# A change to a kernel

A Trainium2 kernel in Tile. Each change is traced through the code before it is run; then its result is given, and at the end why.

## The inputs

From the reference program:

~~~python
D_MODEL = 1024
BATCH = 1
SEQ = 1024
DEPTH = 2
HEAD_DIM = 64
N_GROUPS = 4
GROUP_WIDTH = D_MODEL // N_GROUPS
N_GROUP_HEADS = GROUP_WIDTH // HEAD_DIM
N_IN_SLICES = 13
D_IN = N_IN_SLICES * GROUP_WIDTH
D_FF = 4 * D_MODEL
CONV_WIDTH = 4
RG_LRU_C = 8.0
RET_CHUNK = 128
HGRN_CHUNK = 64
SB_BLOCK = 128
ROPE_BASE = 10000.0
LN_EPS = 1e-5
NORM_EPS = 1e-6
GATE_FLOOR = 1e-30
DEEPNORM_ALPHA = (2 * DEPTH) ** 0.25
DEEPNORM_BETA = (8 * DEPTH) ** -0.25
kernel_name = "hybrid_rglru_retention_stickbreak_hgrn2"
_drawn_inputs = setup_inputs
def setup_inputs(seed: int = 0) -> dict:
    key = jax.random.key(seed)
    ks = jax.random.split(key, 24)
    f32 = jnp.float32
    nrm = lambda k, shape, s: jax.random.normal(k, shape, f32) * s
    lam_u = jax.random.uniform(ks[10], (DEPTH, GROUP_WIDTH), f32, minval=0.9, maxval=0.999)
    lam_p = lam_u ** (1.0 / RG_LRU_C)
    return {
        "x": jax.random.normal(ks[0], (BATCH, SEQ, D_MODEL), f32),
        "ln_in_g": 1.0 + nrm(ks[1], (D_MODEL,), 0.02),
        "ln_in_b": nrm(ks[2], (D_MODEL,), 0.02),
        "w_in": nrm(ks[3], (DEPTH, D_MODEL, D_IN), D_MODEL ** -0.5),
        "conv_w": nrm(ks[4], (DEPTH, CONV_WIDTH, GROUP_WIDTH), CONV_WIDTH ** -0.5),
        "conv_b": nrm(ks[5], (DEPTH, GROUP_WIDTH), 0.02),
        "rg_wa": nrm(ks[6], (DEPTH, N_GROUP_HEADS, HEAD_DIM, HEAD_DIM), HEAD_DIM ** -0.5),
        "rg_ba": nrm(ks[7], (DEPTH, N_GROUP_HEADS, HEAD_DIM), 0.1),
        "rg_wx": nrm(ks[8], (DEPTH, N_GROUP_HEADS, HEAD_DIM, HEAD_DIM), HEAD_DIM ** -0.5),
        "rg_bx": nrm(ks[9], (DEPTH, N_GROUP_HEADS, HEAD_DIM), 0.1),
        "rg_lambda": jnp.log(lam_p) - jnp.log1p(-lam_p),
        "ret_norm_g": 1.0 + nrm(ks[11], (DEPTH, GROUP_WIDTH), 0.02),
        "hgrn_lb_logits": nrm(ks[12], (DEPTH, GROUP_WIDTH), 0.5),
        "hgrn_norm_g": 1.0 + nrm(ks[13], (DEPTH, GROUP_WIDTH), 0.02),
        "w_out": nrm(ks[14], (DEPTH, D_MODEL, D_MODEL), D_MODEL ** -0.5 * DEEPNORM_BETA),
        "ln1_g": 1.0 + nrm(ks[15], (DEPTH, D_MODEL), 0.02),
        "ln1_b": nrm(ks[16], (DEPTH, D_MODEL), 0.02),
        "w_up": nrm(ks[17], (DEPTH, D_MODEL, D_FF), D_MODEL ** -0.5),
        "w_down": nrm(ks[18], (DEPTH, D_FF, D_MODEL), D_FF ** -0.5 * DEEPNORM_BETA),
        "ln2_g": 1.0 + nrm(ks[19], (DEPTH, D_MODEL), 0.02),
        "ln2_b": nrm(ks[20], (DEPTH, D_MODEL), 0.02),
    }
def setup_inputs(seed=0):
    import zlib
    import numpy as np
    out = dict(_drawn_inputs(seed))
    spreads = {}
    factors = {'conv_b': 3.026, 'rg_ba': 8.0, 'rg_bx': 8.0, 'ret_norm_g': 8.0, 'hgrn_norm_g': 8.0}
    for name, (base, spread) in spreads.items():
        noise = np.random.default_rng([zlib.crc32(name.encode()), seed]).standard_normal(out[name].shape)
        drawn = base * np.exp(spread * noise) if base else spread * noise
        out[name] = __import__('jax').numpy.asarray(drawn.astype(out[name].dtype))
    for name, factor in factors.items():
        out[name] = (out[name] * factor).astype(out[name].dtype)
    return out
~~~

## The kernel

This version passes the check below.

~~~python
from contextlib import ExitStack, nullcontext
import numpy as np
import concourse.bass as bass
import concourse.tile as tile
from concourse import mybir
from concourse._compat import with_exitstack
F32 = mybir.dt.float32
F32R = mybir.dt.float32r
BF16 = mybir.dt.bfloat16
U8 = mybir.dt.uint8
I32 = mybir.dt.int32
AF = mybir.ActivationFunctionType
ALU = mybir.AluOpType
AX = mybir.AxisListType
P = 128
S = 1024
DM = 1024
DEPTH = 2
KT = DM // P
NT = S // P
GW = 256
NH = 4
DH = 64
DFF = 4096
LN_EPS = 1e-5
NORM_EPS = 1e-6
GATE_FLOOR = 1e-30
ALPHA = (2 * DEPTH) ** 0.25
LEVELS = (1, 2, 4, 8, 16, 32)
NRAW, NW, NM, NZ = 2, 5, 11, 12
NPG, NPS, NPT, NPO = 3, 2, 2, 1
(A_X, A_G, R_Q, R_K, R_V, R_G, S_Q, S_K, S_V, D_Q, D_F, D_V, D_G) = range(13)
R_CW, R_CB, R_BA, R_BX, R_LAM, R_RG, R_HG, R_LB, N_ROWS = 0, 16, 20, 24, 28, 32, 36, 40, 44
@with_exitstack
def trunk_kernel(ctx, tc, x, ln_in_g, ln_in_b, w_in, conv_w, conv_b, rg_wa, rg_ba, rg_wx, rg_bx, rg_lambda,
                 ret_norm_g, hgrn_lb_logits, hgrn_norm_g, w_out, ln1_g, ln1_b, w_up, w_down, ln2_g, ln2_b,
                 c_ident, c_neg16, c_lmask, c_diag, c_decay, c_rot, c_gam, out, dbg=None):
    nc = tc.nc
    V, A, T = nc.vector, nc.scalar, nc.tensor
    cpool = ctx.enter_context(tc.tile_pool(name="const", bufs=1))
    big = ctx.enter_context(tc.tile_pool(name="big", bufs=1))
    mid = ctx.enter_context(tc.tile_pool(name="mid", bufs=1))
    sm = ctx.enter_context(tc.tile_pool(name="small", bufs=8))
    pg = ctx.enter_context(tc.tile_pool(name="pg", bufs=NPG, space=bass.MemoryType.PSUM))
    pm = ctx.enter_context(tc.tile_pool(name="pm", bufs=1, space=bass.MemoryType.PSUM))
    dpool = ctx.enter_context(tc.tile_pool(name="spill", bufs=1, space=bass.MemoryType.DRAM))
    RES1, RES2 = nc.gpsimd, nc.gpsimd
    def t_act(dt, shape, nm):
        return big.tile(shape, dt, tag="act", name=nm, bufs=8)
    def t_raw(nm):
        return big.tile([P, 1024], F32, tag="wraw", name=nm, bufs=NRAW)
    def t_w(nm):
        return big.tile([P, 1024], F32R, tag="w", name=nm, bufs=2 * NW)
    def t_z(shape, nm, dt=F32):
        return big.tile(shape, dt, tag="z", name=nm, bufs=NZ)
    def t_u(dt, shape, nm):
        return big.tile(shape, dt, tag="u", name=nm, bufs=4)
    def t_m(shape, nm):
        return mid.tile(shape, F32, tag="m", name=nm, bufs=NM)
    def t_s(shape, nm):
        return sm.tile(shape, F32, tag="s", name=nm, bufs=10)
    def p_g():
        return pg.tile([P, 512], F32, tag="g", name="pg")
    def p_s():
        return pm.tile([P, 512], F32, tag="s", name="ps", bufs=NPS)
    def p_t():
        return pm.tile([P, 512], F32, tag="t", name="pt", bufs=NPT)
    def p_o():
        return pm.tile([P, 512], F32, tag="o", name="po", bufs=NPO)
    def weave(*gens):
        gens = list(gens)
        while gens:
            gens = [g for g in gens if next(g, g) is not g]
    def boost():
        return tc.high_priority()
    K = {}
    K["eps"] = cpool.tile([P, 1], F32, name="eps")
    V.memset(K["eps"], LN_EPS)
    A.activation(t_s([P, 1], "warm"), K["eps"], AF.Sqrt)
    def bcast_rows(vec):
        t = t_z([P, DM], "lnp")
        nc.sync.dma_start(out=t, in_=vec.rearrange("(o d) -> o d", o=1).to_broadcast([P, DM]))
        return t
    def rsqrt_small(var, scale, eps, n, nm):
        ve = t_s([P, n], nm + "ve")
        V.tensor_scalar(out=ve, in0=var, scalar1=scale, scalar2=eps, op0=ALU.mult, op1=ALU.add)
        r, t = t_s([P, n], nm + "r"), t_s([P, n], nm + "t")
        V.tensor_scalar(out=r.bitcast(I32), in0=ve.bitcast(I32), scalar1=1, scalar2=None, op0=ALU.logical_shift_right)
        V.tensor_scalar(out=r.bitcast(I32), in0=r.bitcast(I32), scalar1=-1.0, scalar2=float(0x5F3759DF),
                        op0=ALU.mult, op1=ALU.add)
        for _ in range(3):
            V.tensor_tensor(out=t, in0=r, in1=r, op=ALU.mult)
            V.scalar_tensor_tensor(out=t, in0=t, scalar=-0.5, in1=ve, op0=ALU.mult, op1=ALU.mult)
            V.scalar_tensor_tensor(out=r, in0=t, scalar=1.5, in1=r, op0=ALU.add, op1=ALU.mult)
        return r
    def ln_stats(zs):
        n = len(zs)
        st, mv = t_s([P, n, 2, 6], "lnst"), t_s([P, n, 2], "lnmv")
        for i, z in enumerate(zs):
            for j in range(2):
                V.bn_stats(out=st[:, i, j, :], in_=z[:, 512 * j:512 * j + 512])
            V.bn_aggr(out=mv[:, i, :], in_=st[:, i].rearrange("p a b -> p (a b)"))
        var = mv[:, :, 1]
        ve, r, t = t_s([P, n], "lnve"), t_s([P, n], "lnr"), t_s([P, n], "lnt")
        A.activation(r, var, AF.Sqrt, bias=K["eps"])
        V.tensor_scalar(out=ve, in0=var, scalar1=LN_EPS, scalar2=-0.5, op0=ALU.add, op1=ALU.mult)
        V.reciprocal(out=r, in_=r)
        V.tensor_tensor(out=t, in0=r, in1=r, op=ALU.mult)
        V.tensor_tensor(out=t, in0=t, in1=ve, op=ALU.mult)
        V.scalar_tensor_tensor(out=r, in0=t, scalar=1.5, in1=r, op0=ALU.add, op1=ALU.mult)
        return mv[:, :, 0], r
    def ln_unit(zs):
        mean, r = ln_stats(zs)
        for i, z in enumerate(zs):
            V.tensor_scalar(out=z, in0=z, scalar1=mean[:, i:i + 1], scalar2=r[:, i:i + 1], op0=ALU.subtract,
                            op1=ALU.mult)
    def ln_full(z, gb, bb, dst):
        mean, r = ln_stats([z])
        for i in range(2):
            c = slice(512 * i, 512 * i + 512)
            V.scalar_tensor_tensor(out=z[:, c], in0=z[:, c], scalar=mean, in1=gb[:, c], op0=ALU.subtract, op1=ALU.mult)
            V.scalar_tensor_tensor(out=z[:, c], in0=z[:, c], scalar=r, in1=bb[:, c], op0=ALU.mult, op1=ALU.add)
            nc.sync.dma_start(out=dst[:, c], in_=z[:, c])
    class Act:
        def __init__(self, nm):
            self.hi = [[None] * 2 for _ in range(2)]
            self.lo = [[None] * 2 for _ in range(2)]
            self.nm = nm
        def alloc(self, half, g):
            if self.hi[half][g] is None:
                self.hi[half][g] = t_act(F32R, [P, 4, 512], f"{self.nm}h{half}{g}")
                self.lo[half][g] = t_act(F32R, [P, 4, 512], f"{self.nm}l{half}{g}")
            return self.hi[half][g], self.lo[half][g]
        def get(self, which, kt, half):
            return (self.hi if which == 0 else self.lo)[half][kt // 4][:, kt % 4, :]
    def to_act(act, zs, pr, which, hi_on_act):
        half, o = pr // 2, (pr % 2) * 2 * P
        lc = K["lnc"]
        for g in range(4):
            pt = p_t().rearrange("p (k c) -> p k c", k=2)
            h32 = t_m([P, 2, 2 * P], "h32")
            for j in range(2):
                k = 2 * g + j
                for i in range(2):
                    T.transpose(pt[:, j, i * P:(i + 1) * P], zs[i][:, k * P:(k + 1) * P], ident)
                c = 16 * which + k
                A.activation(h32[:, j, :], pt[:, j, :], AF.Identity, scale=lc[:, c:c + 1], bias=lc[:, c + 8:c + 9])
            hi, lo = act.alloc(half, g // 2)
            ks = slice(2 * (g % 2), 2 * (g % 2) + 2)
            hs, ls = hi[:, ks, o:o + 2 * P], lo[:, ks, o:o + 2 * P]
            if hi_on_act:
                A.activation(hs, h32, AF.Copy)
            else:
                V.tensor_copy(hs, h32)
            V.tensor_tensor(out=ls, in0=h32, in1=hs.bitcast(F32), op=ALU.subtract)
    def split_w(raw, nm):
        hi, lo = t_w(nm + "h"), t_w(nm + "l")
        with boost():
            A.activation(hi, raw, AF.Copy)
            V.tensor_tensor(out=lo, in0=raw, in1=hi.bitcast(F32), op=ALU.subtract)
        return hi, lo
    def load_cols(w, cols, nm):
        parts = []
        for g in range(2):
            raw = t_raw(nm)
            rv = raw.rearrange("p (k c) -> p k c", k=4)
            o = 0
            for c0, n in cols:
                nc.sync.dma_start(out=rv[:, :, o:o + n],
                                  in_=w[512 * g:512 * g + 512, c0:c0 + n].rearrange("(k p) c -> p k c", p=P))
                o += n
            hi, lo = [t.rearrange("p (k c) -> p k c", k=4) for t in split_w(raw, nm)]
            parts += [(hi[:, k, :], lo[:, k, :]) for k in range(4)]
        return parts
    def load_rows(w, r0, nm):
        raw = t_raw(nm)
        nc.sync.dma_start(out=raw, in_=w[r0:r0 + P, :])
        return split_w(raw, nm)
    def mm3(ps, pairs):
        n = len(pairs)
        for i, ((ah, al), (bh, bl)) in enumerate(pairs):
            T.matmul(ps, ah, bh, start=(i == 0), stop=False)
            T.matmul(ps, ah, bl, start=False, stop=False)
            T.matmul(ps, al, bh, start=False, stop=(i == n - 1))
    def gemm_cm(w, mt, act, half):
        ps = p_g()
        c = slice(mt * P, mt * P + P)
        mm3(ps, [((w[k][0][:, c], w[k][1][:, c]), (act.get(0, k, half), act.get(1, k, half))) for k in range(KT)])
        return ps
    def gemm_tm(ps, w, act, nt):
        half, t = nt // 4, slice((nt % 4) * P, (nt % 4) * P + P)
        mm3(ps, [((act.get(0, k, half)[:, t], act.get(1, k, half)[:, t]), w[k])
                 for k in range(KT)])
    def gemm_tm_pair(w, act, pr):
        ps = p_g().rearrange("p (t c) -> p t c", t=2)
        for i in range(2):
            gemm_tm(ps[:, i, :], w, act, 2 * pr + i)
        return ps
    def rows_to_cols(col, rows):
        n = rows.shape[0]
        pt = p_t()
        T.transpose(pt[:, :n], rows, ident[:n, :n])
        V.tensor_copy(col, pt[:, :n])
    def load_ln_params():
        rows = t_m([16 * 4, P], "lnrow")
        for i, ap in enumerate((ln_in_g, ln_in_b, ln1_g[0], ln1_b[0], ln2_g[0], ln2_b[0], ln1_g[1], ln1_b[1])):
            nc.scalar.dma_start(out=rows[8 * i:8 * i + 8, :], in_=ap.rearrange("(k p) -> k p", p=P))
        K["lnc"] = cpool.tile([P, 64], F32, name="lnc")
        rows_to_cols(K["lnc"], rows)
    def load_params():
        rows = t_m([N_ROWS, P], "prow")
        for r0, ap in ((R_CW, conv_w.rearrange("l w (k p) -> (l w k) p", p=P)),
                       (R_CB, conv_b.rearrange("l (k p) -> (l k) p", p=P)),
                       (R_BA, rg_ba.rearrange("l (k h) j -> (l k) (h j)", h=2)),
                       (R_BX, rg_bx.rearrange("l (k h) j -> (l k) (h j)", h=2)),
                       (R_LAM, rg_lambda.rearrange("l (k p) -> (l k) p", p=P)),
                       (R_RG, ret_norm_g.rearrange("l (k p) -> (l k) p", p=P)),
                       (R_HG, hgrn_norm_g.rearrange("l (k p) -> (l k) p", p=P)),
                       (R_LB, hgrn_lb_logits.rearrange("l (k p) -> (l k) p", p=P))):
            nc.scalar.dma_start(out=rows[r0:r0 + ap.shape[0], :], in_=ap)
        col = cpool.tile([P, N_ROWS], F32, name="pcol")
        rows_to_cols(col, rows)
        lam = col[:, R_LAM:R_LAM + 4]
        cf = cpool.tile([P, 2, 4], F32, name="cf")
        e = t_s([P, 4], "e")
        A.activation(e, lam, AF.Abs)
        A.activation(e, e, AF.Exp, scale=-1.0)
        V.tensor_scalar(out=e, in0=e, scalar1=1.0, scalar2=None, op0=ALU.add)
        A.activation(e, e, AF.Ln)
        V.scalar_tensor_tensor(out=e, in0=lam, scalar=0.0, in1=e, op0=ALU.min, op1=ALU.subtract)
        V.tensor_scalar(out=cf[:, 0, :], in0=e, scalar1=8.0, scalar2=0.0, op0=ALU.mult, op1=ALU.min)
        V.tensor_scalar(out=cf[:, 1, :], in0=cf[:, 0, :], scalar1=-1.0, scalar2=None, op0=ALU.mult)
        lg = col[:, R_LB:R_LB + 4].rearrange("p (l k) -> p l k", l=2)
        mx = t_s([P, 2], "mx")
        V.tensor_tensor(out=mx, in0=lg[:, 0, :], in1=lg[:, 1, :], op=ALU.max)
        ex = t_s([P, 2, 2], "ex")
        for l in range(2):
            V.tensor_tensor(out=ex[:, l, :], in0=lg[:, l, :], in1=mx, op=ALU.subtract)
        A.activation(ex, ex, AF.Exp)
        sme = t_s([P, 2], "sme")
        V.tensor_tensor(out=sme, in0=ex[:, 0, :], in1=ex[:, 1, :], op=ALU.add)
        V.reciprocal(out=sme, in_=sme)
        for l in range(2):
            V.tensor_tensor(out=ex[:, l, :], in0=ex[:, l, :], in1=sme, op=ALU.mult)
        lb = cpool.tile([P, 2, 2, 2], F32, name="lb")
        V.tensor_tensor(out=lb[:, 0, 0, :], in0=ex[:, 0, :], in1=ex[:, 0, :], op=ALU.subtract)
        V.tensor_tensor(out=lb[:, 0, 1, :], in0=ex[:, 0, :], in1=ex[:, 1, :], op=ALU.add)
        V.tensor_tensor(out=lb[:, 0, 1, :], in0=lb[:, 0, 1, :], in1=ex[:, 0, :], op=ALU.subtract)
        V.tensor_scalar(out=lb[:, 1], in0=lb[:, 0], scalar1=-1.0, scalar2=1.0, op0=ALU.mult, op1=ALU.add)
        return col, cf, lb
    def seg(s, kt=None):
        return [(s * GW, GW)] if kt is None else [(s * GW + kt * P, P)]
    def mixer_d(l, act, wv):
        sg, lbc = K["col"], K["lb"]
        vt = [t_z([P, 8, 2, DH], f"dv{h}") for h in range(2)]
        gt = [t_z([P, 8, 2, DH], f"dg{h}") for h in range(2)]
        def proj_qf(hp):
            w = load_cols(w_in[l], seg(D_Q, hp) + seg(D_F, hp), "wd")
            q, k, f = [], [], []
            oml, lb_ = lbc[:, 1, l, hp:hp + 1], lbc[:, 0, l, hp:hp + 1]
            for half in range(2):
                pq = gemm_cm(w, 0, act, half)
                qt = t_m([P, 512], "dq")
                A.activation(qt, pq, AF.Copy)
                pf = gemm_cm(w, 1, act, half)
                kt_, ft = t_m([P, 512], "dk"), t_m([P, 512], "df")
                A.activation(kt_, pf, AF.Sigmoid, scale=-1.0)
                A.activation(ft, pf, AF.Sigmoid)
                V.tensor_scalar(out=kt_, in0=kt_, scalar1=oml, scalar2=None, op0=ALU.mult)
                V.tensor_scalar(out=ft, in0=ft, scalar1=oml, scalar2=lb_, op0=ALU.mult, op1=ALU.add)
                V.tensor_scalar(out=ft, in0=ft, scalar1=GATE_FLOOR, scalar2=1.0, op0=ALU.max, op1=ALU.min)
                q.append(qt), k.append(kt_), f.append(ft)
            return q, k, f
        def spread(dst, ps, pr, fn):
            pv = ps.rearrange("p t (hp h e) -> p t hp h e", hp=2, h=2)
            c0 = 4 * (pr % 2)
            dv = dst[pr // 2][:, c0:c0 + 4].rearrange("p (t par) hp e -> p t par hp e", par=2)
            for par in range(2):
                for h in range(2):
                    fn(dv[DH * h:DH * h + DH, :, par], pv[DH * par:DH * par + DH, :, :, h, :])
        def proj_v():
            w = wv or load_cols(w_in[l], seg(D_V), "wd")
            for pr in range(4):
                spread(vt, gemm_tm_pair(w, act, pr), pr, lambda d, s_: A.activation(d, s_, AF.Copy))
        def silu(d, s_):
            A.activation(d, s_, AF.Sigmoid)
            V.tensor_tensor(out=d, in0=s_, in1=d, op=ALU.mult)
        def proj_g():
            w = load_cols(w_in[l], seg(D_G), "wd")
            for pr in range(4):
                spread(gt, gemm_tm_pair(w, act, pr), pr, silu)
        def unit(hp, half, q, k, f, state):
            at = t_m([P, 8, DH], "dat")
            t64 = t_s([P, 8], "dt64")
            v = vt[half][:, :, hp, :]
            hr = [slice(0, DH), slice(DH, P)]
            def pairs():
                for c in range(8):
                    for h in range(2):
                        yield c, hr[h], slice(c * DH, (c + 1) * DH)
            def scores():
                ps = p_s().rearrange("p (c t) -> p c t", c=8)
                for c, r, cs in pairs():
                    T.matmul(ps[r, c, :], k[r, cs], q[r, cs], start=True, stop=True)
                return ps
            ps = scores()
            V.tensor_tensor(out=at, in0=ps, in1=K["diag"].unsqueeze(1).to_broadcast([P, 8, DH]), op=ALU.mult)
            V.tensor_tensor(out=q, in0=q, in1=f, op=ALU.mult)
            yield
            tot = f
            for i, m in enumerate(LEVELS):
                ps = scores()
                V.copy_predicated(at, K["lmask"][:, i, :].unsqueeze(1).to_broadcast([P, 8, DH]), ps)
                n = 512 // (2 * m)
                tv = tot.rearrange("p (n two) -> p n two", two=2)
                qv = q.rearrange("p (n two m) -> p n two m", two=2, m=m)
                kv = k.rearrange("p (n two m) -> p n two m", two=2, m=m)
                V.tensor_tensor(out=qv[:, :, 1, :], in0=qv[:, :, 1, :],
                                in1=tv[:, :, 0:1].to_broadcast([P, n, m]), op=ALU.mult)
                V.tensor_tensor(out=kv[:, :, 0, :], in0=kv[:, :, 0, :],
                                in1=tv[:, :, 1:2].to_broadcast([P, n, m]), op=ALU.mult)
                tot = f[:, :n] if n > 8 else t64
                V.tensor_tensor(out=tot, in0=tv[:, :, 0], in1=tv[:, :, 1], op=ALU.mult)
                yield
            pt = p_t().rearrange("p (c d) -> p c d", c=8)
            for c, r, cs in pairs():
                T.matmul(pt[r, c, :], k[r, cs], ident[r, r], start=True, stop=True)
            km = k.rearrange("p (c d) -> p c d", c=8)
            A.activation(km, pt, AF.Copy)
            yield
            pk = p_t().rearrange("p (c e) -> p c e", c=8)
            for c, r, cs in pairs():
                T.matmul(pk[r, c, :], km[r, c, :], v[r, c, :], start=True, stop=True)
            st = f.rearrange("p (c e) -> p c e", c=8)
            if half == 0:
                V.memset(st[:, 0, :], 0.0)
                s_out = sm.tile([P, DH], F32, tag="dso", name="dso", bufs=2)
                state.append(s_out)
            else:
                V.tensor_copy(st[:, 0, :], state[0])
                s_out = None
            for c in range(8):
                d = st[:, c + 1, :] if c < 7 else s_out
                if d is not None:
                    V.scalar_tensor_tensor(out=d, in0=st[:, c, :], scalar=tot[:, c:c + 1], in1=pk[:, c, :],
                                           op0=ALU.mult, op1=ALU.add)
            yield
            po = p_o().rearrange("p (c e) -> p c e", c=8)
            for c, r, cs in pairs():
                T.matmul(po[r, c, :], at[r, c, :], v[r, c, :], start=True, stop=False)
                T.matmul(po[r, c, :], q[r, cs], st[r, c, :], start=False, stop=True)
            yield
            ym = at
            A.activation(ym, po, AF.Square)
            ms = t_s([P, 8], "dms")
            V.tensor_reduce(out=ms, in_=ym, axis=AX.X, op=ALU.add)
            r = rsqrt_small(ms, 1.0 / DH, NORM_EPS, 8, "dn")
            V.tensor_tensor(out=ym, in0=po, in1=r.unsqueeze(2).to_broadcast([P, 8, DH]), op=ALU.mult)
            V.tensor_tensor(out=ym, in0=ym, in1=gt[half][:, :, hp, :], op=ALU.mult)
            yield
            pt = p_t()
            for c, r, cs in pairs():
                T.matmul(pt[r, cs], ym[r, c, :], ident[r, r], start=True, stop=True)
            A.activation(y[:, hp, half * 512:half * 512 + 512], pt, AF.Identity,
                         scale=sg[:, R_HG + 2 * l + hp:R_HG + 2 * l + hp + 1])
        y = t_u(F32, [P, 2, S], "yd")
        proj_v()
        proj_g()
        for hp in range(2):
            q, k, f = proj_qf(hp)
            with boost():
                state = []
                weave(*[unit(hp, h, q[h], k[h], f[h], state) for h in range(2)])
        return y
    def mixer_c(l, act):
        vt = t_u(F32, [P, 8, 256], "cv")
        def proj_v():
            w = load_cols(w_in[l], seg(S_V), "wc")
            for pr in range(4):
                A.activation(vt[:, 2 * pr:2 * pr + 2, :], gemm_tm_pair(w, act, pr), AF.Copy)
        def proj_qk(hp):
            w = load_cols(w_in[l], seg(S_Q, hp) + seg(S_K, hp), "wc")
            q, k = [[t_z([P, S], f"c{n}{h}", F32R) for h in range(2)] for n in "qk"]
            kl = t_z([P, S], "ckl", F32R)
            hr = [slice(0, DH), slice(DH, P)]
            for half in range(2):
                s = slice(half * 512, half * 512 + 512)
                ps = gemm_cm(w, 0, act, half)
                for h in range(2):
                    A.activation(q[h][hr[h], s], ps[hr[h], :], AF.Copy)
                    V.tensor_tensor(out=q[h][hr[1 - h], s], in0=ps[hr[h], :], in1=q[h][hr[h], s].bitcast(F32),
                                    op=ALU.subtract)
                ps = gemm_cm(w, 1, act, half)
                for h in range(2):
                    A.activation(k[h][hr[h], s], ps[hr[h], :], AF.Copy)
                    A.activation(k[h][hr[1 - h], s], ps[hr[h], :], AF.Copy)
                    V.tensor_tensor(out=kl[hr[h], s], in0=ps[hr[h], :], in1=k[h][hr[h], s].bitcast(F32),
                                    op=ALU.subtract)
            return q, k + [kl]
        def block(hp, nb, q, k, po):
            L = (nb + 1) * P
            segs = [(0, L)] if L <= 512 else [(512, L), (0, 512)]
            carry = [None, None]
            for (k0, k1) in segs:
                wd = k1 - k0
                n = wd // P
                diag = k1 == L
                wts = []
                for par in range(2):
                    hr = slice(DH * par, DH * par + DH)
                    pz = p_s()
                    qb = q[par][:, nb * P:(nb + 1) * P]
                    T.matmul(pz[:, :wd], qb, k[par][:, k0:k1], start=True, stop=False)
                    T.matmul(pz[:, :wd], qb[hr], k[2][hr, k0:k1], start=False, stop=not diag)
                    if diag:
                        T.matmul(pz[:, wd - P:wd], K["ident16"], K["neg16"], start=False, stop=True)
                    a, s = t_m([P, 512], "ca"), t_m([P, 512], "cs")
                    A.activation(a[:, :wd], pz[:, :wd], AF.Sigmoid, scale=-0.125)
                    A.activation(s[:, :wd], pz[:, :wd], AF.Sigmoid, scale=0.125)
                    V.tensor_tensor_scan(out=a[:, :wd][:, ::-1], data0=a[:, :wd][:, ::-1],
                                         data1=K["zero"].to_broadcast([P, wd]), initial=1.0 if diag else carry[par],
                                         op0=ALU.mult, op1=ALU.add)
                    V.tensor_tensor(out=s[:, :wd - 1], in0=s[:, :wd - 1], in1=a[:, 1:wd], op=ALU.mult)
                    if not diag:
                        V.tensor_tensor(out=s[:, wd - 1:wd], in0=s[:, wd - 1:wd], in1=carry[par], op=ALU.mult)
                    if k0 > 0:
                        cc = t_s([P, 1], "cc")
                        V.tensor_copy(cc, a[:, 0:1])
                        carry[par] = cc
                    pt = p_t()
                    for j in range(n):
                        T.transpose(pt[:, j * P:(j + 1) * P], s[:, j * P:(j + 1) * P], ident)
                    wt = a
                    A.activation(wt[:, :wd], pt[:, :wd], AF.Copy)
                    wts.append(wt)
                for j in range(n):
                    kb = k0 // P + j
                    for par in range(2):
                        e = (2 * hp + par) * DH
                        T.matmul(po[DH * par:DH * par + DH, (nb % 4) * P:(nb % 4 + 1) * P],
                                 vt[:, kb, e:e + DH], wts[par][:, j * P:(j + 1) * P],
                                 start=(diag and j == 0), stop=(k0 == 0 and j == n - 1))
        def pair(hp, q, k):
            for half in range(2):
                po = p_o()
                for nb in range(4 * half, 4 * half + 4):
                    block(hp, nb, q, k, po)
                A.activation(y[:, hp, half * 512:half * 512 + 512], po, AF.Copy)
        q0, k0 = proj_qk(0)
        proj_v()
        y = t_u(F32, [P, 2, S], "yc")
        with boost():
            pair(0, q0, k0)
        q1, k1 = proj_qk(1)
        with boost():
            pair(1, q1, k1)
        return y
    def proj_b(l, act, which, dst):
        for i, s in enumerate(which):
            w = load_cols(w_in[l], seg(s), "wb")
            for pr in range(4):
                ps = gemm_tm_pair(w, act, pr)
                d = dst[pr][:, i]
                if s == R_G:
                    A.activation(d, ps, AF.Sigmoid)
                    V.tensor_tensor(out=d, in0=ps, in1=d, op=ALU.mult)
                else:
                    A.activation(d, ps, AF.Copy)
    def rotary(qk):
        wk = t_u(F32, [P, 2, 2, 512], "rot")
        for pr in range(4):
            for which in range(2):
                ct = wk[:, which, 0].rearrange("p (y h d) -> p y h d", y=2, d=32)
                tb = wk[:, which, 1].rearrange("p (h two d) -> p h two d", two=2, d=32)
                nc.sync.dma_start(out=ct, in_=c_rot[pr, which])
                d = qk[pr][:, which].rearrange("p t (h two d) -> p (t h) two d", two=2, d=32)
                V.tensor_tensor(out=tb[:, :, 0, :], in0=d[:, :, 1, :], in1=ct[:, 1], op=ALU.mult)
                V.tensor_tensor(out=tb[:, :, 1, :], in0=d[:, :, 0, :], in1=ct[:, 1], op=ALU.mult)
                V.tensor_tensor(out=d, in0=d, in1=ct[:, 0].unsqueeze(2).to_broadcast([P, 8, 2, 32]), op=ALU.mult)
                V.tensor_tensor(out=d[:, :, 0, :], in0=d[:, :, 0, :], in1=tb[:, :, 0, :], op=ALU.subtract)
                V.tensor_tensor(out=d[:, :, 1, :], in0=d[:, :, 1, :], in1=tb[:, :, 1, :], op=ALU.add)
    def mixer_b(l, qk, vg, y):
        st = sm.tile([P, 2, P], F32, tag="bst", name="bst", bufs=1)
        V.memset(st, 0.0)
        for pr in range(4):
            po = p_o().rearrange("p (t c) -> p t c", t=2)
            for t in range(2):
                pt = p_t().rearrange("p (a c) -> p a c", a=4)
                for i in range(2):
                    for hp in range(2):
                        T.transpose(pt[:, 2 * i + hp, :], qk[pr][:, i, t, hp * P:(hp + 1) * P], ident)
                qT = t_m([P, 4, P], "bqT")
                A.activation(qT, pt, AF.Copy)
                sc = t_m([P, 4, P], "bsc")
                scv = sc.rearrange("p (hp h) i -> p hp h i", h=2)
                for h in range(2):
                    r = slice(DH * h, DH * h + DH)
                    psc = p_s()[:, :256].rearrange("p (hp i) -> p hp i", hp=2)
                    for hp in range(2):
                        T.matmul(psc[:, hp, :], qT[r, 2 + hp, :], qT[r, hp, :], start=True, stop=True)
                    V.tensor_tensor(out=scv[:, :, h, :], in0=psc, in1=K["decay"][:, h], op=ALU.mult)
                for hp in range(2):
                    T.matmul(po[:, t, P * hp:P * hp + P], qT[:, hp, :], st[:, hp, :], start=True, stop=False)
                    for h in range(2):
                        hc = slice(P * hp + DH * h, P * hp + DH * h + DH)
                        T.matmul(po[:, t, hc], sc[:, 2 * hp + h, :], vg[pr][:, 0, t, hc], start=False, stop=(h == 1))
                if pr == 3 and t == 1:
                    continue
                pk = p_t()
                for h in range(4):
                    hr = slice(DH * (h % 2), DH * (h % 2) + DH)
                    hc = slice(DH * h, DH * h + DH)
                    T.matmul(pk[hr, DH * (h // 2):DH * (h // 2) + DH], qk[pr][:, 1, t, hc],
                             vg[pr][:, 0, t, hc], start=True, stop=True)
                for h in range(2):
                    r = slice(DH * h, DH * h + DH)
                    for hp in range(2):
                        V.scalar_tensor_tensor(out=st[r, hp, r], in0=st[r, hp, r], scalar=K["gam"][r, hp:hp + 1],
                                               in1=pk[r, DH * hp:DH * hp + DH], op0=ALU.mult, op1=ALU.add)
            bs, mv = t_s([P, 8, 6], "bbs"), t_s([P, 8, 2], "bmv")
            pv = po.rearrange("p t (h e) -> p (t h) e", e=DH)
            for i in range(8):
                V.bn_stats(out=bs[:, i, :], in_=pv[:, i, :])
                V.bn_aggr(out=mv[:, i, :], in_=bs[:, i, :])
            r = rsqrt_small(mv[:, :, 1], 1.0, NORM_EPS, 8, "bn")
            ym = t_m([P, 2, 256], "bym")
            yv = ym.rearrange("p t (h e) -> p (t h) e", e=DH)
            V.tensor_tensor(out=yv, in0=pv, in1=mv[:, :, 0:1].to_broadcast([P, 8, DH]), op=ALU.subtract)
            V.tensor_tensor(out=yv, in0=yv, in1=r.unsqueeze(2).to_broadcast([P, 8, DH]), op=ALU.mult)
            V.tensor_tensor(out=ym, in0=ym, in1=vg[pr][:, 1], op=ALU.mult)
            pt = p_t().rearrange("p (hp t c) -> p hp t c", hp=2, t=2)
            for hp in range(2):
                for t in range(2):
                    T.transpose(pt[:, hp, t, :], ym[:, t, hp * P:(hp + 1) * P], ident)
                A.activation(y[:, hp, pr * 256:pr * 256 + 256].rearrange("p (t c) -> p t c", t=2), pt[:, hp],
                             AF.Identity, scale=K["col"][:, R_RG + 2 * l + hp:R_RG + 2 * l + hp + 1])
            yield
    def proj_a(l, act):
        xs, gs = [], []
        for kt in range(2):
            w = load_cols(w_in[l], seg(A_X, kt) + seg(A_G, kt), "wa")
            xa, g = t_z([P, S], "axa"), t_z([P, S], "ag")
            for half in range(2):
                hs = slice(512 * half, 512 * half + 512)
                A.activation(xa[:, hs], gemm_cm(w, 0, act, half), AF.Copy)
                A.activation(g[:, hs], gemm_cm(w, 1, act, half), AF.Gelu_apprx_tanh)
            xs.append(xa), gs.append(g)
        return xs, gs
    def mixer_a(l, xs, gs, y):
        col, cf = K["col"], K["cf"]
        bd = t_m([P, 2, 2, P], "bd")
        V.memset(bd, 0.0)
        for g, wg in ((0, rg_wa), (1, rg_wx)):
            for par in range(2):
                r = slice(DH * par, DH * par + DH)
                nc.sync.dma_start(out=bd[r, g, :, r], in_=wg[l].rearrange("(k two) i j -> two i k j", two=2)[par])
        hs = [None, None]
        def pc(row, kt):
            return col[:, row + 2 * l + kt:row + 2 * l + kt + 1]
        def unit(kt, half):
            t0 = 512 * half
            xa = xs[kt]
            xc = t_m([P, 512], "axc")
            def cw(w):
                return col[:, R_CW + 8 * l + 2 * w + kt:R_CW + 8 * l + 2 * w + kt + 1]
            V.tensor_scalar(out=xc, in0=xa[:, t0:t0 + 512], scalar1=cw(3), scalar2=pc(R_CB, kt),
                            op0=ALU.mult, op1=ALU.add)
            for w in (2, 1, 0):
                d = 3 - w
                o = max(0, d - t0)
                V.scalar_tensor_tensor(out=xc[:, o:], in0=xa[:, t0 + o - d:t0 + 512 - d], scalar=cw(w), in1=xc[:, o:],
                                       op0=ALU.mult, op1=ALU.add)
            pr_, pi = p_s(), p_s()
            T.matmul(pr_, bd[:, 0, kt, :], xc, start=True, stop=True)
            T.matmul(pi, bd[:, 1, kt, :], xc, start=True, stop=True)
            r, ig = t_m([P, 512], "ar"), t_m([P, 512], "ai")
            A.activation(r, pr_, AF.Sigmoid, bias=pc(R_BA, kt))
            A.activation(ig, pi, AF.Sigmoid, bias=pc(R_BX, kt))
            V.tensor_tensor(out=xc, in0=xc, in1=ig, op=ALU.mult)
            th = ig
            A.activation(th, r, AF.Tanh, scale=cf[:, 1, 2 * l + kt:2 * l + kt + 1])
            A.activation(r, r, AF.Exp, scale=cf[:, 0, 2 * l + kt:2 * l + kt + 1])
            a2 = t_m([P, 512], "aa")
            A.activation(a2, r, AF.Square)
            V.scalar_tensor_tensor(out=a2, in0=a2, scalar=1.0, in1=th, op0=ALU.add, op1=ALU.mult)
            A.activation(a2, a2, AF.Sqrt)
            V.tensor_tensor(out=xc, in0=xc, in1=a2, op=ALU.mult)
            h = a2
            V.tensor_tensor_scan(out=h, data0=r, data1=xc, initial=0.0 if half == 0 else hs[kt],
                                 op0=ALU.mult, op1=ALU.add)
            if half == 0:
                hs[kt] = sm.tile([P, 1], F32, tag="ahs", name="ahs", bufs=2)
                V.tensor_copy(hs[kt], h[:, 511:512])
            V.tensor_tensor(out=y[:, kt, t0:t0 + 512], in0=h, in1=gs[kt][:, t0:t0 + 512], op=ALU.mult)
        for kt in range(2):
            for half in range(2):
                unit(kt, half)
    def cload(nm, ap, dt=F32):
        K[nm] = cpool.tile(list(ap.shape), dt, name=nm)
        if dt == F32:
            nc.scalar.dma_start(out=K[nm], in_=ap)
        else:
            t = t_m(list(ap.shape), "c32")
            nc.scalar.dma_start(out=t, in_=ap)
            V.tensor_copy(K[nm], t)
    spill = dpool.tile([NT, P, DM], F32, name="spill")
    def residual_rows(g, b):
        r = bcast_rows(g), bcast_rows(b)
        for t in r:
            V.tensor_scalar(out=t, in0=t, scalar1=ALPHA, scalar2=None, op0=ALU.mult)
        return r
    def residual(z, gb, bb, eng):
        eng.tensor_tensor(out=z, in0=z, in1=gb, op=ALU.mult)
        eng.tensor_tensor(out=z, in0=z, in1=bb, op=ALU.add)
    act = Act("x0")
    zs = [t_z([P, DM], "z") for _ in range(NT)]
    def load_x(nt):
        nc.sync.dma_start(out=zs[nt], in_=x[0, nt * P:(nt + 1) * P, :])
    for nt in range(2):
        load_x(nt)
    ident = cpool.tile([P, P], F32, name="ident")
    nc.sync.dma_start(out=ident, in_=c_ident)
    load_ln_params()
    first_w = load_cols(w_in[0], [(D_V * GW, GW)], "wd")
    for nt in range(2, NT):
        load_x(nt)
    for pr in range(NT // 2):
        zp = zs[2 * pr:2 * pr + 2]
        ln_unit(zp)
        to_act(act, zp, pr, 0, True)
        for i in range(2):
            nc.sync.dma_start(out=spill[2 * pr + i], in_=zp[i])
    res_g, res_b = ln_in_g, ln_in_b
    K["col"], K["cf"], K["lb"] = load_params()
    cload("diag", c_diag)
    cload("lmask", c_lmask, U8)
    cload("ident16", c_ident, BF16)
    cload("neg16", c_neg16, BF16)
    cload("decay", c_decay)
    cload("gam", c_gam)
    K["zero"] = cpool.tile([P, 1], F32, name="zero")
    V.memset(K["zero"], 0.0)
    for l in range(DEPTH):
        ys = [None] * 4
        ys[3] = mixer_d(l, act, first_w if l == 0 else None)
        ys[2] = mixer_c(l, act)
        qk = [t_z([P, 2, 2, 256], f"bqk{i}") for i in range(4)]
        proj_b(l, act, (R_Q, R_K), qk)
        rotary(qk)
        xs, gs = proj_a(l, act)
        ys[0] = t_u(F32, [P, 2, S], "ya")
        with boost():
            mixer_a(l, xs, gs, ys[0])
        vg = [t_z([P, 2, 2, 256], f"bvg{i}") for i in range(4)]
        proj_b(l, act, (R_V, R_G), vg)
        ya = Act("y")
        def split_y(g, t0, n):
            half, o = t0 // 512, t0 % 512
            hi, lo = ya.alloc(half, g // 2)
            ks = slice(2 * (g % 2), 2 * (g % 2) + 2)
            src = ys[g][:, :, t0:t0 + n]
            A.activation(hi[:, ks, o:o + n], src, AF.Copy)
            V.tensor_tensor(out=lo[:, ks, o:o + n], in0=src, in1=hi[:, ks, o:o + n].bitcast(F32), op=ALU.subtract)
        for half in range(2):
            for g in (3, 2, 0):
                split_y(g, 512 * half, 512)
        ys[1] = t_u(F32, [P, 2, S], "yb")
        with boost():
            for pr, _ in enumerate(mixer_b(l, qk, vg, ys[1])):
                split_y(1, 256 * pr, 256)
        if dbg is not None and l == dbg[0]:
            for g in range(4):
                nc.sync.dma_start(out=dbg[1][g], in_=ys[g])
        gb, bb = residual_rows(res_g, res_b)
        zs = []
        for nt in range(NT):
            z = t_z([P, DM], "z")
            nc.sync.dma_start(out=z, in_=spill[nt])
            residual(z, gb, bb, RES1)
            zs.append(z)
        act = Act("m")
        for cq in (0, 2):
            ws = [load_cols(w_out[l], [((cq + i) * 256, 256)], "wo") for i in range(2)]
            for nt in range(NT):
                for i in range(2):
                    ps = p_g()[:, :256]
                    gemm_tm(ps, ws[i], ya, nt)
                    zc = zs[nt][:, (cq + i) * 256:(cq + i) * 256 + 256]
                    V.tensor_tensor(out=zc, in0=zc, in1=ps, op=ALU.add)
                if cq == 2 and nt % 2:
                    ln_unit(zs[nt - 1:nt + 1])
                    to_act(act, zs[nt - 1:nt + 1], nt // 2, 2 * l + 1, True)
        nxt = Act("x") if l + 1 < DEPTH else None
        NCH = DFF // 512
        for c in range(NCH):
            us, wu = [None, None], [None, None]
            for i, half in ((0, 0), (1, 0), (0, 1), (1, 1)) if c == 0 else ((0, 0), (0, 1), (1, 0), (1, 1)):
                if wu[i] is None:
                    wu[i] = load_cols(w_up[l], [(c * 512 + i * 256, 256)], "wu")
                    us[i] = t_u(F32R, [P, 2, S], "uh"), t_u(F32R, [P, 2, S], "ul")
                uh, ul = us[i]
                for f in range(2):
                    ps = gemm_cm(wu[i], f, act, half)
                    r, u = t_m([P, 512], "mr"), t_m([P, 512], "mu")
                    A.activation(r, ps, AF.Relu)
                    V.tensor_tensor(out=u, in0=ps, in1=r, op=ALU.mult)
                    s = slice(half * 512, half * 512 + 512)
                    A.activation(uh[:, f, s], u, AF.Copy)
                    V.tensor_tensor(out=ul[:, f, s], in0=u, in1=uh[:, f, s].bitcast(F32), op=ALU.subtract)
            if c == 0:
                gb, bb = residual_rows(ln1_g[l], ln1_b[l])
                for nt in range(NT):
                    residual(zs[nt], gb, bb, RES2)
            if c == NCH - 1 and nxt is None:
                gb, bb = bcast_rows(ln2_g[l]), bcast_rows(ln2_b[l])
            ws = [load_rows(w_down[l], c * 512 + i * P, "wd") for i in range(4)]
            for nt in range(NT):
                t = slice(nt * P, nt * P + P)
                for n in range(2):
                    ps = p_g()
                    o = slice(n * 512, n * 512 + 512)
                    mm3(ps, [((us[i][0][:, f, t], us[i][1][:, f, t]), (ws[2 * i + f][0][:, o], ws[2 * i + f][1][:, o]))
                             for i in range(2) for f in range(2)])
                    zc = zs[nt][:, o]
                    V.tensor_tensor(out=zc, in0=zc, in1=ps, op=ALU.add)
                if c == NCH - 1:
                    if nxt is None:
                        ln_full(zs[nt], gb, bb, out[0, nt * P:(nt + 1) * P, :])
                    elif nt % 2:
                        zp = zs[nt - 1:nt + 1]
                        ln_unit(zp)
                        to_act(nxt, zp, nt // 2, 2 * l + 2, True)
                        for i in range(2):
                            nc.sync.dma_start(out=spill[nt - 1 + i], in_=zp[i])
        act = nxt
        res_g, res_b = ln2_g[l], ln2_b[l]
def constants():
    f32 = np.float32
    ident = np.eye(P, dtype=f32)
    neg = np.where(np.arange(P)[None, :] < np.arange(P)[:, None], 0.0, -1e30).astype(f32)
    i = np.arange(DH)
    lm = np.zeros((P, len(LEVELS), DH), f32)
    for n, m in enumerate(LEVELS):
        kb, qb = i[:, None] // m, i[None, :] // m
        lm[:, n, :] = np.tile((qb % 2 == 1) & (kb == qb - 1), (2, 1))
    diag = np.tile(np.eye(DH, dtype=f32), (2, 1))
    lg = np.log1p(-np.exp2(-5.0 - np.arange(NH))).astype(f32).astype(np.float64)
    pos = np.arange(P, dtype=np.float64)
    dec = np.where(pos[:, None, None] <= pos[None, None, :], np.exp(-P * lg)[None, :, None], 0.0).astype(f32)
    dec = np.ascontiguousarray(dec.reshape(P, 2, 2, P).transpose(0, 2, 1, 3))
    gam = np.exp(P * lg).astype(f32)
    gcol = np.zeros((P, 2), f32)
    for h in range(NH):
        gcol[DH * (h % 2):DH * (h % 2) + DH, h // 2] = gam[h]
    inv = np.power(10000.0, -np.arange(0, DH, 2) / DH).astype(f32)
    ang = (np.arange(S, dtype=f32)[:, None] * inv[None, :]).astype(f32).astype(np.float64)
    cs = np.stack([np.cos(ang), np.sin(ang)])
    qd, kd = np.exp(lg[None, :] * (pos[:, None] + 1)), np.exp(lg[None, :] * (P - 1 - pos[:, None])) / 8.0
    rot = np.zeros((4, 2, P, 2, 2, NH, 32), f32)
    for pr in range(4):
        for t in range(2):
            c = cs[:, (2 * pr + t) * P:(2 * pr + t + 1) * P, :]
            for w, d in enumerate((qd, kd)):
                rot[pr, w, :, :, t] = np.einsum("ypd,ph->pyhd", c, d)
    rot = rot.reshape(4, 2, P, 2, 8, 32)
    return dict(c_ident=ident, c_neg16=neg, c_lmask=lm, c_diag=diag,
                c_decay=dec, c_rot=rot, c_gam=gcol)
_INS = ['x', 'ln_in_g', 'ln_in_b', 'w_in', 'conv_w', 'conv_b', 'rg_wa', 'rg_ba', 'rg_wx', 'rg_bx', 'rg_lambda',
        'ret_norm_g', 'hgrn_lb_logits', 'hgrn_norm_g', 'w_out', 'ln1_g', 'ln1_b', 'w_up', 'w_down', 'ln2_g', 'ln2_b']
_OUTS = [((1, S, DM), 'float32')]
def kernel(**inputs):
    import concourse.bacc as _bacc
    from concourse.bass_utils import run_bass_kernel_spmd as _run
    nc = _bacc.Bacc("TRN2", target_bir_lowering=False, num_devices=1, dynamic_dma_scratch_size=1024)
    arrays, args = {}, []
    given = {name: np.ascontiguousarray(inputs[name]) for name in _INS}
    given.update(constants())
    for name, a in given.items():
        arrays[f"in_{name}_dram"] = a
        args.append(nc.dram_tensor(f"in_{name}_dram", a.shape, mybir.dt.from_np(a.dtype), kind="ExternalInput").ap())
    for i, (shape, dtype) in enumerate(_OUTS):
        dt = mybir.dt.from_np(np.dtype(dtype))
        args.append(nc.dram_tensor(f"out_{i}_dram", shape, dt, kind="ExternalOutput").ap())
    with tile.TileContext(nc) as tc:
        trunk_kernel(tc, *args)
    r = _run(nc, [arrays], core_ids=[0])
    return r.results[0]["out_0_dram"]
~~~

## The check

Each version is built for the chip and then run in the instruction-level simulator with its race detector on. The run must end, and the outputs must be finite and agree with the reference within bounds. A version can fail by a data race, a semaphore race, a deadlock, NaN or inf, wrong values, a read of memory that it has not written, or a refusal by the build. The simulator fills memory that was never written with NaN and refuses most reads of bytes that still belong to an earlier tile. Tile gives a tile its slot at its first write; tiles of one tag take their slots in the order in which the code first writes them, while other ready work may be reordered; a deadlock over slots is found when the kernel is built.

## Change 1, to the kernel above

~~~diff
--- before.py
+++ after.py
@@ -44,6 +44,7 @@
     pg = ctx.enter_context(tc.tile_pool(name="pg", bufs=NPG, space=bass.MemoryType.PSUM))
     pm = ctx.enter_context(tc.tile_pool(name="pm", bufs=1, space=bass.MemoryType.PSUM))
     dpool = ctx.enter_context(tc.tile_pool(name="spill", bufs=1, space=bass.MemoryType.DRAM))
+    FIRST = ((0, 1), (1, 2), (2, 4), (4, 6), (6, 8))
     RES1, RES2 = nc.gpsimd, nc.gpsimd
     def t_act(dt, shape, nm):
         return big.tile(shape, dt, tag="act", name=nm, bufs=8)
@@ -133,25 +134,21 @@
             return self.hi[half][g], self.lo[half][g]
         def get(self, which, kt, half):
             return (self.hi if which == 0 else self.lo)[half][kt // 4][:, kt % 4, :]
-    def to_act(act, zs, pr, which, hi_on_act):
-        half, o = pr // 2, (pr % 2) * 2 * P
-        lc = K["lnc"]
-        for g in range(4):
-            pt = p_t().rearrange("p (k c) -> p k c", k=2)
-            h32 = t_m([P, 2, 2 * P], "h32")
-            for j in range(2):
-                k = 2 * g + j
-                for i in range(2):
+    def to_act(act, zs, nt, gcol, bcol):
+        half, o, n = nt // 4, (nt % 4) * P, len(zs)
+        kn = 4 // n
+        for g in range(KT // kn):
+            pt = p_t().rearrange("p (k c) -> p k c", k=kn)
+            h32 = t_m([P, kn, n * P], "h32")
+            for j in range(kn):
+                k = kn * g + j
+                for i in range(n):
                     T.transpose(pt[:, j, i * P:(i + 1) * P], zs[i][:, k * P:(k + 1) * P], ident)
-                c = 16 * which + k
-                A.activation(h32[:, j, :], pt[:, j, :], AF.Identity, scale=lc[:, c:c + 1], bias=lc[:, c + 8:c + 9])
-            hi, lo = act.alloc(half, g // 2)
-            ks = slice(2 * (g % 2), 2 * (g % 2) + 2)
-            hs, ls = hi[:, ks, o:o + 2 * P], lo[:, ks, o:o + 2 * P]
-            if hi_on_act:
-                A.activation(hs, h32, AF.Copy)
-            else:
-                V.tensor_copy(hs, h32)
+                A.activation(h32[:, j, :], pt[:, j, :], AF.Identity, scale=gcol[:, k:k + 1], bias=bcol[:, k:k + 1])
+            k0 = kn * g
+            hi, lo = act.alloc(half, k0 // 4)
+            hs, ls = [t[:, k0 % 4:k0 % 4 + kn, o:o + n * P] for t in (hi, lo)]
+            A.activation(hs, h32, AF.Copy)
             V.tensor_tensor(out=ls, in0=h32, in1=hs.bitcast(F32), op=ALU.subtract)
     def split_w(raw, nm):
         hi, lo = t_w(nm + "h"), t_w(nm + "l")
@@ -201,12 +198,16 @@
         pt = p_t()
         T.transpose(pt[:, :n], rows, ident[:n, :n])
         V.tensor_copy(col, pt[:, :n])
-    def load_ln_params():
-        rows = t_m([16 * 4, P], "lnrow")
-        for i, ap in enumerate((ln_in_g, ln_in_b, ln1_g[0], ln1_b[0], ln2_g[0], ln2_b[0], ln1_g[1], ln1_b[1])):
-            nc.scalar.dma_start(out=rows[8 * i:8 * i + 8, :], in_=ap.rearrange("(k p) -> k p", p=P))
-        K["lnc"] = cpool.tile([P, 64], F32, name="lnc")
-        rows_to_cols(K["lnc"], rows)
+    def load_ln_params(nm, g, b, eng):
+        g, b = [ap.rearrange("(r p) -> r p", p=P) if len(ap.shape) == 1 else ap.rearrange("l (k p) -> (l k) p", p=P)
+                for ap in (g, b)]
+        n = g.shape[0]
+        rows = t_m([2 * n, P], "lnrow")
+        for i, ap in enumerate((g, b)):
+            eng.dma_start(out=rows[n * i:n * i + n, :], in_=ap)
+        col = cpool.tile([P, 2 * n], F32, name=nm)
+        rows_to_cols(col, rows)
+        return col[:, :n], col[:, n:]
     def load_params():
         rows = t_m([N_ROWS, P], "prow")
         for r0, ap in ((R_CW, conv_w.rearrange("l w (k p) -> (l w k) p", p=P)),
@@ -616,20 +617,22 @@
     zs = [t_z([P, DM], "z") for _ in range(NT)]
     def load_x(nt):
         nc.sync.dma_start(out=zs[nt], in_=x[0, nt * P:(nt + 1) * P, :])
-    for nt in range(2):
-        load_x(nt)
     ident = cpool.tile([P, P], F32, name="ident")
-    nc.sync.dma_start(out=ident, in_=c_ident)
-    load_ln_params()
+    nc.scalar.dma_start(out=ident, in_=c_ident)
+    load_x(0)
+    ln_in = load_ln_params("lnc0", ln_in_g, ln_in_b, nc.scalar)
+    load_x(1)
     first_w = load_cols(w_in[0], [(D_V * GW, GW)], "wd")
     for nt in range(2, NT):
         load_x(nt)
-    for pr in range(NT // 2):
-        zp = zs[2 * pr:2 * pr + 2]
+    for n0, n1 in FIRST:
+        zp = zs[n0:n1]
         ln_unit(zp)
-        to_act(act, zp, pr, 0, True)
-        for i in range(2):
-            nc.sync.dma_start(out=spill[2 * pr + i], in_=zp[i])
+        to_act(act, zp, n0, *ln_in)
+        for i in range(n0, n1):
+            nc.sync.dma_start(out=spill[i], in_=zs[i])
+    ln1 = load_ln_params("lnc1", ln1_g, ln1_b, nc.gpsimd)
+    ln2 = load_ln_params("lnc2", ln2_g, ln2_b, nc.gpsimd)
     res_g, res_b = ln_in_g, ln_in_b
     K["col"], K["cf"], K["lb"] = load_params()
     cload("diag", c_diag)
@@ -689,7 +692,7 @@
                     V.tensor_tensor(out=zc, in0=zc, in1=ps, op=ALU.add)
                 if cq == 2 and nt % 2:
                     ln_unit(zs[nt - 1:nt + 1])
-                    to_act(act, zs[nt - 1:nt + 1], nt // 2, 2 * l + 1, True)
+                    to_act(act, zs[nt - 1:nt + 1], nt - 1, *[c[:, 8 * l:8 * l + 8] for c in ln1])
         nxt = Act("x") if l + 1 < DEPTH else None
         NCH = DFF // 512
         for c in range(NCH):
@@ -729,7 +732,7 @@
                     elif nt % 2:
                         zp = zs[nt - 1:nt + 1]
                         ln_unit(zp)
-                        to_act(nxt, zp, nt // 2, 2 * l + 2, True)
+                        to_act(nxt, zp, nt - 1, *[c[:, 8 * l:8 * l + 8] for c in ln2])
                         for i in range(2):
                             nc.sync.dma_start(out=spill[nt - 1 + i], in_=zp[i])
         act = nxt
~~~

### Trace

1. Hunks in order.
   - `FIRST` is a Python tuple of tile ranges.
   - `to_act` takes a start tile `nt` and two column views. It handles one or two z tiles and touches tags "t" (PSUM), "m" and "act".
   - `load_ln_params` makes one constant tile per parameter pair and takes the DMA engine as an argument.
   - The prologue moves `ident` to the scalar queue, splits the pair loop into five groups, and loads `lnc1` and `lnc2` through gpsimd.
   - Two later `to_act` calls pass slices of `ln1` and `ln2`.

2. Does `FIRST` cover every tile once? The ranges are 0, 1, 2–3, 4–5 and 6–7, which is eight tiles. The spill loop `for i in range(n0, n1)` writes `spill[i]` from `zs[i]`, using absolute indices into the full list. All eight rows of `spill` are written before the residual reads them.

3. `to_act`, first trip: nt=0, n=1.
   - `kn = 4`, and g runs over 0 and 1. `pt` is [P,4,128], 2 KiB, one bank. `h32` is [P,4,128], 2048 bytes, which equals the "m" slot.
   - At g=0, k runs 0..3, `k0 = 0`, `alloc(0, 0)`, and the slice is `hi[:, 0:4, 0:128]`, shape [P,4,128], matching `h32`.
   - At g=1, k runs 4..7, `k0 = 4`, `alloc(0, 1)`, slice 0:4 again.
   - Trip two has nt=1 and o=128, in the same act tiles.

4. Middle trip: nt=2, n=2, so `kn = 2`, half=0, o=256.
   - g=0..3 gives k0 = 0, 2, 4, 6, alloc index 0, 0, 1, 1, slot starts 0, 2, 0, 2, columns 256:512.
   - Last trip: nt=6, half=1, o=256.
   - Together, half 0 receives columns 0:128, 128:256 and 256:512; half 1 receives 0:256 and 256:512. No column of an act tile is missed.

5. Does `ln_unit` hold for a single tile? `ln_stats` gives `mv` as [P,1,2] and `r` as [P,1]. The slices `mean[:, i:i + 1]` and `r[:, i:i + 1]` at i=0 are [P,1]. The five "s" tiles per call fit in 10 buffers, and the group's last reader is its own `tensor_scalar`, so slots come back without depending on a later tile.

6. `load_ln_params("lnc0", ...)`: a one-dimensional AP becomes [8,128], so `rows` is [16,128]. DMAs fill partitions 0:8 and 8:16, all of it. `T.transpose(pt[:, :n], rows, ident[:n, :n])` uses n=16, and `col` is [P,16]: gains in 0:8, offsets in 8:16, as returned. For `ln1` the AP is [16,128], `rows` is [32,128], filled 0:16 and 16:32, and `col` is [P,32], with gains in 0:16 and offsets in 16:32.

7. Are the right layers selected? The old `which = 2*l + 1` picked ln1 of layer l. The new `c[:, 8 * l:8 * l + 8]` picks row group l of `(l k)`, the same. The old `which = 2` at l=0 was ln2 of layer 0; the new slice 0:8 of `ln2` is that. At l=1 `nxt` is None. The comprehension variable `c` is local to it and leaves the chunk counter `c` intact.

8. Might the three `col` tiles share one slot with `pcol`, since the pool has `bufs=1`? A default tag taken from the variable would do that and block the build. In `cload`, the single line `K[nm] = cpool.tile(list(ap.shape), dt, name=nm)` creates `diag`, `decay` and others that live together in the same pool, so distinct names already yield distinct slots. The new names `lnc0`, `lnc1`, `lnc2` differ from each other and from `pcol`.

9. Space, as the margin is small.
   - big: act 65536, wraw 8192, w 40960, z 49152, u 32768, total 196608. m: 11×2048 = 22528.
   - small: 1920 + 512 + 1024 + 64 = 3520.
   - Constants before, with 32-byte padding, are about 4320. The new three tiles take 64+128+128 = 320 against 256.
   - Sum: 227040. Active 229376 less the 1024-byte scratch leaves 228352. It fits, with about 1,200 to spare.

10. The gpsimd DMAs are new: this kernel issued none before, and `dynamic_dma_scratch_size=1024` is small. Is the ring large enough? The Trainium skill's DMA page puts descriptors at 16 bytes in SBUF rings, so 1024 bytes hold 64 per partition. Each of the four loads has 16 rows of 512 contiguous bytes; spread over 16 engines that is one data descriptor plus one completion per side. Even all four queued need far fewer than 64. They neither cast nor transpose, and destination is SBUF. How the builder treats so small a scratch is not printed; on the count, nothing overflows.

11. Are the moved reads ordered? `ident` is now loaded on the scalar queue, and `rows_to_cols` and `to_act` read it on TensorE. Tile tracks the tile's write and puts a wait on the DMA's completion, whichever queue issued it. The same holds for `lnrow` from gpsimd, and `lnc1`, read by ScalarE in the first layer's `w_out` stage, gets a wait on VectorE's copy that writes it.

12. Slot order: in "m" the lnrow of `lnc0` precedes the `h32` tiles, and those of `lnc1` and `lnc2` follow all of them. Each lnrow is released by its transpose, which needs only `ident` and a "t" bank; each "t" bank is released by its copy. No tile waits for a later one of its tag. "act" and "z" keep their first-write order.

13. PSUM: with n=1, four transposes fill one bank while ScalarE reads each quarter after it is written. ScalarE and TensorE touching one bank at once would collide, but Tile serializes any same-bank pair of two engines within a tensor. The transposes do not accumulate, so clearing the bits costs nothing.

14. Weighing: indices, shapes, layers and space all close. The riskiest new access is the gpsimd load into `lnrow` with the small scratch; `rows = t_m([2 * n, P], "lnrow")`, with 16 short rows per DMA, keeps its descriptor count low. `lnc` has no remaining reader under its old name. The forecast is that the version will pass.

Verdict before the run: it passes the check (chance of passing: 88 in 100).

### Result

The version passed the check.

## Why change 1 passed

A near version deadlocked:

~~~text
DeadlockException: Deadlock detected!
Tile lnc_398 (needed by I-401, InstTensorCopy from kernel.py::200) is waiting for a slot of tag 'lnc' (without tag= or offset=, a tile's tag is its name) of pool 'const' (bufs=1); all of that tag's slots are held by lnc_391.
Tile pt_10566 (needed by I-10568, InstMatmult from kernel.py::146) is waiting for a slot of tag 't' of pool 'pm' (bufs=2); all of that tag's slots are held by pt_10554, pt_399.
Tile wd_12087 (needed by I-12088, InstDMACopy from kernel.py::166) is waiting for a slot of tag 'wraw' of pool 'big' (bufs=2); all of that tag's slots are held by wd_11431, wd_12080.
[cut]
~~~

From that version to this one:

~~~diff
--- before.py
+++ after.py
@@ -199,5 +199,5 @@
         T.transpose(pt[:, :n], rows, ident[:n, :n])
         V.tensor_copy(col, pt[:, :n])
-    def load_ln_params(g, b, eng):
+    def load_ln_params(nm, g, b, eng):
         g, b = [ap.rearrange("(r p) -> r p", p=P) if len(ap.shape) == 1 else ap.rearrange("l (k p) -> (l k) p", p=P)
                 for ap in (g, b)]
@@ -206,5 +206,5 @@
         for i, ap in enumerate((g, b)):
             eng.dma_start(out=rows[n * i:n * i + n, :], in_=ap)
-        col = cpool.tile([P, 2 * n], F32, name="lnc")
+        col = cpool.tile([P, 2 * n], F32, name=nm)
         rows_to_cols(col, rows)
         return col[:, :n], col[:, n:]
@@ -621,5 +621,5 @@
     nc.scalar.dma_start(out=ident, in_=c_ident)
     load_x(0)
-    ln_in = load_ln_params(ln_in_g, ln_in_b, nc.scalar)
+    ln_in = load_ln_params("lnc0", ln_in_g, ln_in_b, nc.scalar)
     load_x(1)
     first_w = load_cols(w_in[0], [(D_V * GW, GW)], "wd")
@@ -632,6 +632,6 @@
         for i in range(n0, n1):
             nc.sync.dma_start(out=spill[i], in_=zs[i])
-    ln1 = load_ln_params(ln1_g, ln1_b, nc.gpsimd)
-    ln2 = load_ln_params(ln2_g, ln2_b, nc.gpsimd)
+    ln1 = load_ln_params("lnc1", ln1_g, ln1_b, nc.gpsimd)
+    ln2 = load_ln_params("lnc2", ln2_g, ln2_b, nc.gpsimd)
     res_g, res_b = ln_in_g, ln_in_b
     K["col"], K["cf"], K["lb"] = load_params()
~~~

The easiest place to break is `load_ln_params`: one source line creates three tiles in `const`, a pool with `bufs=1`. The line that keeps it right is `col = cpool.tile([P, 2 * n], F32, name=nm)`. The message states the rule: "without tag= or offset=, a tile's tag is its name". With "lnc0", "lnc1" and "lnc2", each tile has its own tag and slot.

The near version used `name="lnc"` for all three. Counting ids back from I-401, lnc_391 is likely the `ln1` tile and lnc_398 the `ln2` tile. The first, `ln_in`, could give its slot back after the prologue. `ln1` could not: layer 1's `to_act` after `w_out` still reads it. So the copy `V.tensor_copy(col, pt[:, :n])`, I-401, waited for the slot, and its source pt_399 held one of two "t" banks.

The other holder, pt_10554, likely belongs to layer 0's `to_act` with `ln2`, whose `AF.Identity` needs the column that I-401 never wrote. pt_10566 then had no bank, and layer 1's read of lnc_391, which would release it, was never reached. The stalled "wraw" tile is likely a consequence.

The build found this, so that version gave no program.

The trace in hindsight. Step 8 decided it: it asked whether the `col` tiles share a slot and closed that with their distinct names, inferring the tag rule from `cload`. The near version's message confirms that rule.

Step 12 is false in "follow all of them": the `lnrow` tiles of `lnc1` and `lnc2` follow only the 16 prologue `h32` tiles (2+2+4+4+4). The `to_act` calls in the layers write 48 more after them.

Step 14 ranks the gpsimd load as riskiest; the near version shows that the `const` slot was the place to name.

Step 10 rested partly on how the builder treats the small scratch, which is not printed. The pass shows that the scratch served and that the space of step 9 fits, for the build and simulator. No chip run is shown.

To carry over. When a helper that makes a tile in a `bufs=1` pool, without a `bufs=` of its own, comes to be called several times, check that each call gives a distinct tag (here, the name), or that the earlier tile's last reader can run before the next tile's first write.
